# A change to a kernel

A Trainium2 kernel in raw Bass. Each change is traced through the code before it is run; then its result is given, and at the end why.

## The inputs

From the reference program:

~~~python
D_MODEL = 1024
BATCH = 1
SEQ = 512
DEPTH = 1
GRID_W = 64
CTX_LEN = 256
RMS_EPS = 1e-6
D_MIX = 2 * D_MODEL
HEAD_DIM = 64
SSD_WIDTH = D_MIX // 2
SSD_HEADS = SSD_WIDTH // HEAD_DIM
SSD_GROUPS = 4
SSD_HPG = SSD_HEADS // SSD_GROUPS
SSD_STATE = 128
SSD_CONV = 5
SSD_CHUNK = 128
SSD_CONV_DIM = SSD_WIDTH + 2 * SSD_GROUPS * SSD_STATE
HY_WIDTH = D_MIX - SSD_WIDTH
HY_HEADS = HY_WIDTH // HEAD_DIM
HY_ORDER = 2
HY_SHORT = 3
HY_EMB = 33
HY_BANDS = (HY_EMB - 1) // 2
HY_HIDDEN = 64
HY_TARGET = 1e-2
HY_FAST_DECAY = 0.3
HY_SLOW_DECAY = 1.5
HY_MAX_DECAY = math.log(HY_TARGET) / HY_FAST_DECAY
HY_MIN_DECAY = math.log(HY_TARGET) / HY_SLOW_DECAY
PEER_HEADS = 8
PEER_KEYS = 128
PEER_EXPERTS = PEER_KEYS * PEER_KEYS
PEER_TOPK = 16
PEER_DKEY = 256
PEER_BLOCK = 128
OFF_XBC = SSD_WIDTH
OFF_DT = OFF_XBC + SSD_CONV_DIM
OFF_HY = OFF_DT + 2 * SSD_HEADS
D_IN_PROJ = OFF_HY + (HY_ORDER + 1) * HY_WIDTH
DEPTH_2 = 2
ROPE_THETA = 10000.0
Q_BLOCK = 128
MLA_HEADS = 8
def setup_inputs(seed=0):
    out = dict(first_inputs(seed))
    for name, value in second_inputs(seed + 1).items():
        if name != "x":
            out[name + "_2"] = value
    return out
def setup_inputs(seed=0):
    import zlib
    import numpy as np
    out = dict(_drawn_inputs(seed))
    spreads = {}
    factors = {'ctx': 3.095,
     'norm1': 2.821,
     'ssd_conv_b': 3.69,
     'ssd_d': 8.0,
     'ssd_norm': 4.584,
     'hy_b1': 3.011,
     'hy_norm': 4.807,
     'final_norm': 2.749,
     'ctx_2': 3.59,
     'b_mod_2': 8.0,
     'ln1_g_2': 11.782,
     'ln1_b_2': 12.63,
     'ln2_g_2': 11.363,
     'ln2_b_2': 13.233,
     'ffn_conv_b_2': 38.386,
     'mla_q_norm_2': 8.0,
     'mla_w_qb_2': 7.876,
     'mla_kv_norm_2': 8.0,
     'mla_w_kvb_2': 2.805,
     'swa_sink_2': 64.0,
     'diff_lam_q1_2': 2.905,
     'diff_lam_k1_2': 5.572,
     'diff_lam_q2_2': 8.0,
     'diff_lam_k2_2': 8.0,
     'diff_subln_g_2': 64.0}
    for name, (base, spread) in spreads.items():
        noise = np.random.default_rng([zlib.crc32(name.encode()), seed]).standard_normal(out[name].shape)
        drawn = base * np.exp(spread * noise) if base else spread * noise
        out[name] = jnp.asarray(drawn.astype(out[name].dtype))
    for name, factor in factors.items():
        out[name] = (out[name] * factor).astype(out[name].dtype)
    return out
~~~

## The kernel

This version passes the check below. Parts that the changes do not touch are left out, as marked.

~~~python
import math
from contextlib import ExitStack
import numpy as np
import concourse.bass as bass
from concourse import mybir
F = mybir.dt.float32
FR = mybir.dt.float32r
U32 = mybir.dt.uint32
ALU = mybir.AluOpType
AF = mybir.ActivationFunctionType
AX = mybir.AxisListType.X
EPS = 1e-6
# ... lines 13 to 17 left out
SQ = ["ident", "ones", "le", "ge", "gt", "lt", "m256", "m1024", "m64", "m128", "iota", "r96", "r128",
# ... lines 19 to 25 left out
def v3(ap, b):
    return ap.rearrange("p (a b) -> p a b", b=b)
def v4(ap, b, c):
    return ap.rearrange("p (a b c) -> p a b c", b=b, c=c)
def bc(ap, axis, shape):
    return ap.unsqueeze(axis).to_broadcast(shape)
# ... lines 32 to 34 left out
    def up(self, *name):
        self.n += 1
        if name:
            self.name(*name)
        return self.sem, 1
    def name(self, *name):
        assert name not in self.names, name
        self.names[name] = self.n
    def at(self, *name):
        return self.sem, 1 if self.table is None else self.table[name]
# ... lines 45 to 49 left out
    def up(self):
        self.n += 16
        return self.sem, 16
    def at(self, nth=1):
        return self.sem, 16 * nth
class Eng:
    def __init__(self, e):
        self.e, self.had = e, {}
    def wait_ge(self, *counts):
        for c in counts:
            if c is None:
                continue
            if isinstance(c, list):
                self.wait_ge(*c)
                continue
            sem, n = c
            if n > self.had.get(id(sem), 0):
                self.had[id(sem)] = n
                self.e.wait_ge(sem, n)
class Blank:
    def then_inc(self, sem, n):
        return self
# ... lines 72 to 78 left out
        self.nc, self.size, self.offset, self.at, self.names = nc, size, offset, 0, {}
    def take(self, name, n, dtype=F):
        self.at += -self.at % 8
        a, self.at = self.at, self.at + n
        assert self.at <= self.size, (name, self.at, self.size)
        key = f"{name}_{a}_{n}"
        if key not in self.names:
            self.names[key] = self.nc.alloc_sbuf_tensor_at(key, [128, n], dtype, offset=self.offset + 4 * a)
        return self.names[key][:, :]
# ... lines 88 to 91 left out
        self.ap, self.table, self.use, self.user, self.prev, self.ends, self.at = ap, table, {}, [None] * 8, {}, {}, {}
    def take(self, name, n=1, among=(0, 1, 2, 3, 4, 5, 6, 7)):
        i = self.at.get(among, 0)
        i += -i % n
        if i + n > len(among):
            i = 0
        self.at[among] = (i + n) % len(among)
        ids = among[i:i + n]
        assert ids[-1] - ids[0] == n - 1 and name not in self.use, name
        self.use[name] = ids
        self.prev[name] = [self.user[b] for b in ids]
        for b in ids:
            self.user[b] = name
        return self.of(name)
# ... lines 106 to 108 left out
    def free(self, name):
        if self.table is None:
            return []
        return [c for p in self.prev[name] if p is not None for c in self.table[p]]
    def over(self, name, *counts):
        self.ends.setdefault(name, []).extend(counts)
class Ring:
# ... lines 116 to 123 left out
    def at(self, name):
        i = self.place[name]
        return self.sems[i % self.n], 16 * (i // self.n + 1)
# ... lines 127 to 129 left out
    def load(self, sp, last=None):
        while self.next < len(self.order) and (last is None or self.next <= self.place[last]):
            name, src, w, parts = self.order[self.next]
            if self.next >= self.n and self.table is not None:
                sp.wait_ge(*self.table[self.order[self.next - self.n][0]])
            sp.e.dma_start(self.of(name), src).then_inc(self.sems[self.next % self.n], 16)
            self.next += 1
class Weights:
    def __init__(self, k, tiles, slots):
# ... lines 139 to 141 left out
        for i, (name, _, _, lead, n, back) in enumerate(tiles):
            self.when[name] = []
            while due < len(tiles) and due <= i + lead:
# ... lines 145 to 151 left out
                self.when[name].append(t)
# ... lines 153 to 182 left out
        bank = k.B.take((name, s))
# ... lines 184 to 197 left out
    m.at = k.base
# ... lines 199 to 211 left out
    m.at = sprev
    k.ch, k.cl = [m.rounded("ch", 256) for _ in range(8)], [m.rounded("cl", 256) for _ in range(8)]
    k.raws, k.accs = [m.take("raw", 776) for _ in range(2)], [m.take("acc", 768) for _ in range(2)]
    m.at = k.rest
    k.f3 = v3(m.take("xin", 4096), 512)
    m.at = k.base
    k.c3 = v3(m.take("cin", 2048), 256)
    m.at = at_xl
    k.sqt, k.rstd1 = [m.take("sq1", 768) for _ in range(2)], m.take("rstd1", 768)
    m.at = at_BT
    k.mrow = m.take("mrow", 2048)
    m.at = at_small
# ... lines 224 to 232 left out
    e, P, V, A, B, R = pe.e, k.P, k.V, k.A, k.B, k.R
    pe.wait_ge(k.consts)
    for s, n in enumerate((512, 256)):
        bank = B.take(("ms1", s))
# ... lines 237 to 250 left out
    bank = B.take("modT")
# ... lines 252 to 260 left out
        bank = B.take(("xT", j), 2)
# ... lines 262 to 271 left out
    bank = B.take("dtT")
# ... lines 273 to 277 left out
def vector_inproj(k, dv):
    e, P, V, A, B, R = dv.e, k.P, k.V, k.A, k.B, k.R
# ... lines 280 to 292 left out
    e.tensor_tensor(m[:, 0:16, :], v3(B.of("modT")[:, 0:32], 2), bc(k.vec["bmod"][:, 0:16], 2, [128, 16, 2]),
# ... lines 294 to 310 left out
        bank = B.of(("xT", j))
# ... lines 312 to 372 left out
    e.tensor_tensor(v3(a, 32), v3(dt, 32), bc(AA, 1, [128, 6, 32]), ALU.mult).then_inc(*V.up("end", "inproj"))
def scalar_inproj(k, ac):
    e, P, V, A, B, R, W = ac.e, k.P, k.V, k.A, k.B, k.R, k.W
# ... lines 376 to 394 left out
    for s, (lo, hi, src, g, xh, xo) in enumerate(k.inputs1):
        for j in range(8):
            ac.wait_ge(V.at("norm1", s, j), V.at("gain1"))
            x = src[:, j, :]
            e.activation(x, x, AF.Identity, scale=g[:, j:j + 1], bias=k.mod1[:, j, s:s + 1]).then_inc(*A.up())
# ... lines 400 to 407 left out
    for j in range(16):
# ... lines 409 to 416 left out
        if j >= 12:
            e.activation(k.C3[:, j - 12, :], acc[:, 0:512], AF.Silu).then_inc(*A.up("silu1", j))
            continue
# ... lines 420 to 428 left out
    e.activation(ex, ex, AF.Exp, scale=-1.0).then_inc(*A.up("dtexp"))
# ... lines 430 to 432 left out
    e, W, G = po.e, k.W, k.G
# ... lines 434 to 449 left out
    m.at = k.rest + 5120
    k.xws = [m.take("xw", 1024) for _ in range(2)]
    m.at = k.rest
# ... lines 453 to 461 left out
def tensor_ssd(k, pe):
    e, P, V, A, G, B, S = pe.e, k.P, k.V, k.A, k.G, k.B, k.sq
# ... lines 464 to 466 left out
    for n, mk in enumerate(["le", "ge", "gt", "lt", "ones", "ones"]):
        o = b0[:, 96 * n:96 * n + 96] if n < 5 else b1[:, 0:96]
        i = mm(e, o, S[mk], k.a[:, :, 16 * (n % 2):16 * (n % 2) + 16])
# ... lines 470 to 480 left out
    for c in range(4):
        cs = slice(128 * c, 128 * c + 128)
        bank = B.take(("CB", c), 1, SIX)
# ... lines 484 to 501 left out
        for g in range(4):
            for d in range(2):
                bank = B.take(("L", c, g, d), 1, SIX)
                pe.wait_ge(G.at("aL", c, g, d), B.free(("L", c, g, d)))
                for h in range(4):
                    i = mm(e, bank[:, 128 * h:128 * h + 128], k.aL[d][:, 128 * h:128 * h + 128], S[MASKS[d][2]])
# ... lines 508 to 512 left out
        for i2 in range(2):
            bank = B.take(("yT", c, i2), 1, SIX)
            pe.wait_ge(B.free(("yT", c, i2)))
            for q in range(4):
                f = 4 * i2 + q
                i = turn_in(k, e, bank[:, 128 * q:128 * q + 128], k.ys[c % 2][:, 128 * f:128 * f + 128])
            i.then_inc(*P.up("yT", c, i2))
    P.name("end", "ssd2")
    everyone(k, pe, "ssd2")
    tensor_norms(k, pe, "ssdn", 4, 2, lambda n: k.xlflat[:, 512 * n:512 * n + 512], S["m256"])
    P.name("end", "ssd")
def vector_ssd(k, dv):
    e, P, V, A, G, B, S = dv.e, k.P, k.V, k.A, k.G, k.B, k.sq
# ... lines 526 to 530 left out
    for d, order in ORDERS:
        prev, cur = None, (0 if d == 0 else 3)
        for st, c in enumerate(order):
# ... lines 534 to 542 left out
            else:
                dv.wait_ge(V.now())
                e.tensor_tensor(v3(dst, 64), v3(Sp[:, d, prev, :], 64), bc(E5[:, 2, d, c], 2, [128, 16, 64]), ALU.mult).then_inc(*V.up())
# ... lines 546 to 551 left out
    for c in range(4):
        cs, y = slice(128 * c, 128 * c + 128), k.ys[c % 2]
        bank = B.of(("CB", c))
        dv.wait_ge(P.at("CB", c))
        for d in range(2):
            e.tensor_tensor(v3(k.CB[d], 128), v3(bank, 128), bc(S[MASKS[d][0]], 1, [128, 4, 128]), ALU.mult).then_inc(*V.up())
        B.over(("CB", c), V.now())
        dv.wait_ge(P.at("off", c, 0), c > 1 and P.at("yT", c - 2, 1) or None)
        e.tensor_tensor(v3(y, 64), v3(B.of(("off", c, 0)), 64), bc(E5[:, 0, 0, c], 2, [128, 16, 64]), ALU.mult).then_inc(*V.up())
        B.over(("off", c, 0), V.now())
        dv.wait_ge(P.at("off", c, 1))
        e.tensor_tensor(v3(tmp, 64), v3(B.of(("off", c, 1)), 64), bc(E5[:, 0, 1, c], 2, [128, 16, 64]), ALU.mult).then_inc(*V.up())
# ... lines 564 to 567 left out
        e.tensor_tensor(v3(tmp, 64), v3(k.xl3[:, c, :], 64), bc(k.row["dskip"], 2, [128, 16, 64]), ALU.mult).then_inc(*V.up())
        dv.wait_ge(V.now())
        e.tensor_tensor(y, y, tmp, ALU.add).then_inc(*V.up())
        for g in range(4):
            for d in range(2):
                M = k.M[2 * (g % 2) + d]
                dv.wait_ge(A.at("M", c, g, d))
                e.tensor_tensor(v3(M, 128), v3(M, 128), bc(k.CB[d][:, 128 * g:128 * g + 128], 1, [128, 4, 128]), ALU.mult).then_inc(*V.up("M", c, g, d))
# ... lines 576 to 578 left out
        for i2 in range(2):
            z = k.z3[:, 4 * i2:4 * i2 + 4, cs]
            dv.wait_ge(P.at("yT", c, i2))
            e.tensor_tensor(z, z, v3(B.of(("yT", c, i2)), 128), ALU.mult).then_inc(*V.up())
            B.over(("yT", c, i2), V.now())
# ... lines 584 to 592 left out
    e, P, V, A, B = ac.e, k.P, k.V, k.A, k.B
# ... lines 594 to 612 left out
def pool_ssd(k, po):
    e, P, V, A, G, S = po.e, k.P, k.V, k.A, k.G, k.sq
    everyone(k, po, "inproj")
    n = 0
    for d, order in ORDERS:
        po.wait_ge(V.at("wd", d))
        for st, c in enumerate(order):
# ... lines 620 to 622 left out
            e.tensor_tensor(v3(xw, 64), v3(xs, 64), bc(k.wd4[:, d, c], 2, [128, 16, 64]), ALU.mult).then_inc(*G.up("xw", d, st))
# ... lines 624 to 627 left out
    for c in range(4):
        po.wait_ge(P.at("yb", c - 1, 3) if c else None)
        for d in range(2):
            e.tensor_tensor(v3(k.xd[d], 64), v3(k.xl3[:, c, :], 64), bc(k.dt[:, c, 16 * d:16 * d + 16], 2, [128, 16, 64]), ALU.mult).then_inc(*G.up("xd", c, d))
        for g in range(4):
            for d in range(2):
                h0 = 16 * d + 4 * g
                po.wait_ge(P.at("L", *divmod(4 * c + g - 1, 4), d) if c or g else None)
                e.tensor_tensor(v3(k.aL[d], 128), bc(S[MASKS[d][1]], 1, [128, 4, 128]), bc(k.a[:, c, h0:h0 + 4], 2, [128, 4, 128]),
# ... lines 637 to 643 left out
        bank = k.B.take((key, g))
# ... lines 645 to 649 left out
def scalar_norms(k, ac, key, groups, tiles, x, sq, out, ready=None):
# ... lines 651 to 671 left out
    m.at = k.base + 12288
# ... lines 673 to 681 left out
    m.at = top
# ... lines 683 to 687 left out
    m.at = k.base + 4096
# ... lines 689 to 693 left out
def tensor_hyena(k, pe):
    e, P, V, A, G, B, R = pe.e, k.P, k.V, k.A, k.G, k.B, k.R
# ... lines 696 to 714 left out
        bank = B.take(("dir", n))
# ... lines 716 to 728 left out
    for n, (hf, od) in enumerate(ORDER_HY):
        pe.wait_ge(G.at("fold", n, 1))
        for ft in range(4):
            fs = slice(128 * ft, 128 * ft + 128)
            for part, Mx, x in ((0, k.KC, k.fE), (1, k.KS, k.fO)):
# ... lines 734 to 736 left out
                pairs = [(Mx[:, tt, fs], x[:, o + tt, :]) for tt in range(2)]
                if part and ft == 0:
                    pairs += [(k.NY[:, tt, :], k.fE[:, tt, :]) for tt in range(2)]
                for i2, (w, x2) in enumerate(pairs):
                    i = mm(e, bank, w, x2, i2 == 0, i2 == len(pairs) - 1)
# ... lines 742 to 748 left out
        for ft in range(4):
            fs = slice(128 * ft, 128 * ft + 128)
            for part, Mx in ((0, k.HC), (1, k.HS)):
# ... lines 752 to 754 left out
                for tt in range(2):
                    i = mm(e, bank, Mx[:, tt, fs], k.ut[:, o + tt, :], tt == 0, tt == 1)
# ... lines 757 to 759 left out
        for j in range(4):
# ... lines 761 to 763 left out
            for half, (fc, fs) in enumerate((((0, 1), (2, 3)), ((2, 3), (0, 1)))):
                pairs = [(k.he[:, ft, js], k.IC[:, ft, :]) for ft in fc] + [(k.ho[:, ft, js], k.IS[:, ft, :]) for ft in fs]
                for i2, (w, x2) in enumerate(pairs):
                    i = mm(e, bank[:, 256 * half:256 * half + 256], w, x2, i2 == 0, i2 == 3)
# ... lines 768 to 772 left out
    e, P, V, A, G, B, R = dv.e, k.P, k.V, k.A, k.G, k.B, k.R
# ... lines 774 to 881 left out
    e, P, V, A, G, B, W = ac.e, k.P, k.V, k.A, k.G, k.B, k.W
# ... lines 883 to 914 left out
    e, P, V, A, G, B, W = po.e, k.P, k.V, k.A, k.G, k.B, k.W
# ... lines 916 to 939 left out
        if n < 3:
            filters(n + 1)
    G.name("end", "hyena")
def lay_out(k):
    k.mem.at = k.base + 8192
    k.h = v3(k.mem.take("h", 4096), 512)
def tensor_out(k, pe):
    e, P, B, R = pe.e, k.P, k.B, k.R
    everyone(k, pe, "hyena")
    for j in range(8):
        bank = B.take(("out", j))
        pe.wait_ge(B.free(("out", j)))
        for i2 in range(2):
            w, x = R.of(("wout", j, i2)), (k.z3, k.x2)[i2]
            pe.wait_ge(R.at(("wout", j, i2)))
            for q in range(8):
                i = mm(e, bank, w[:, 128 * q:128 * q + 128], x[:, q, :], i2 == 0 and q == 0, i2 == 1 and q == 7)
            i.then_inc(*P.up("out", j, i2))
            R.over(("wout", j, i2), P.now())
    P.name("end", "out")
def vector_out(k, dv):
    e, P, V, B = dv.e, k.P, k.V, k.B
    everyone(k, dv, "hyena")
    dv.wait_ge(k.xin[0].at(2))
    for j in range(8):
        dv.wait_ge(P.at("out", j, 1))
        e.scalar_tensor_tensor(out=k.h[:, j, :], in0=B.of(("out", j)), scalar=k.mod1[:, 16 + j, 0:1], in1=k.h[:, j, :],
                               op0=ALU.mult, op1=ALU.add).then_inc(*V.up("h", j))
        B.over(("out", j), V.now())
    V.name("end", "out")
def scalar_out(k, ac):
    everyone(k, ac, "hyena")
    k.A.name("end", "out")
def pool_out(k, po):
    everyone(k, po, "hyena")
    po.e.dma_start(k.h, k.d["xT"]).then_inc(*k.xin[0].up())
    k.G.name("end", "out")
NO, EARLY = 4, 6
def lay_peer(k):
    m = k.mem
    m.at = k.base
    k.pfh, k.pfl = [m.rounded("pfh", 512) for _ in range(8)], [m.rounded("pfl", 512) for _ in range(8)]
    m.at = low = k.base + 12288
    k.psq = [m.take("psq", 512) for _ in range(2)]
    k.prstd, k.pg2 = m.take("prstd", 512), m.take("pg2", 8)
    k.pft = [m.take("pft", 512) for _ in range(8)]
    m.at = low
    k.EG = [m.take("EG", 512) for _ in range(3)]
    k.kt = m.take("kt", 256)
    at1 = m.at
    k.qs = [m.take("qs", 512) for _ in range(2)]
    k.sc = [m.take("sc", 512) for _ in range(3)]
    k.s2 = [m.take("s2", 512) for _ in range(2)]
    m.at += 512
    k.val, k.idx = v3(m.take("val", 1024), 256), v3(m.take("idx", 1024, U32), 256)
    k.fidx = v3(m.take("fidx", 1024), 256)
    k.cand, k.oh = m.take("cand", 2048), m.take("oh", 2048)
# ... lines 997 to 1002 stand in the diff
    m.at = at2
    k.gl0 = [m.take("gl0", 512) for _ in range(EARLY)]
    k.stage = [m.take("stage", 4096) for _ in range(2)]
    m.at = low
    k.Ah, k.Al = [m.rounded("Ah", 512) for _ in range(4)], [m.rounded("Al", 512) for _ in range(4)]
    k.gl, k.pr = [m.take("gl", 512) for _ in range(3)], [m.take("pr", 512) for _ in range(3)]
    k.Gb = [m.take("Gb", 2048) for _ in range(2)]
    k.cb2 = [m.take("crow", 1024) for _ in range(2)]
    k.junk = m.take("junk", 1024)
    m.at = low
    k.fsq = [m.take("fsq", 512) for _ in range(2)]
    k.frstd = m.take("frstd", 512)
def tensor_route(k, pe):
    e, P, V, A, G, B = pe.e, k.P, k.V, k.A, k.G, k.B
    everyone(k, pe, "out")
    bank = B.take("ms2")
    pe.wait_ge(B.free("ms2"))
    for j in range(8):
        pe.wait_ge(A.at("sq2", j))
        mm(e, bank, k.sq["m1024"], k.psq[j % 2], j == 0, j == 7).then_inc(*P.up("sq2", j))
    P.name("end", "norm2")
    everyone(k, pe, "norm2")
    def scores(n):
        bank = B.take(("sc", n))
        pe.wait_ge(A.at("qs", n), k.ktl.at(), B.free(("sc", n)))
        for tt in range(4):
            i = mm(e, bank[:, 128 * tt:128 * tt + 128], k.qs[n % 2][:, 128 * tt:128 * tt + 128], k.kt[:, 128 * (n % 2):128 * (n % 2) + 128])
        i.then_inc(*P.up("sc", n))
    for n in range(16):
        project(k, pe, ("wq", n), k.px, SEG1)
        if n:
            scores(n - 1)
    scores(15)
    P.name("end", "top")
    for n in range(EARLY):
        project(k, pe, ("U", n), k.px, SEG1)
    everyone(k, pe, "top")
    def choose(tt):
        bank = B.take(("eg", tt), 1, (7,))
        pe.wait_ge(V.at("esel", tt), V.at("gate", tt), B.free(("eg", tt)))
        for i2, src in enumerate((k.esel[:, 0:128], k.esel[:, 128:256], k.gate)):
            i = turn_in(k, e, bank[:, 128 * i2:128 * i2 + 128], src)
        i.then_inc(*P.up("eg", tt))
    choose(0)
# ... lines 1047 to 1056 stand in the diff
            choose(tt + 1)
# ... lines 1058 to 1067 stand in the diff
    e, V = dv.e, k.V
    for a, v, x, tmp in groups:
        e.max(v[:, 0:8], a).then_inc(*V.up())
    dv.wait_ge(V.now())
    for a, v, x, tmp in groups:
        e.match_replace(tmp, v[:, 0:8], a, LOW).then_inc(*V.up())
    for a, v, x, tmp in groups:
        e.max_index(x[:, 0:8], v[:, 0:8], a).then_inc(*V.up())
    dv.wait_ge(V.now())
    for a, v, x, tmp in groups:
        e.max(v[:, 8:16], tmp).then_inc(*V.up())
    dv.wait_ge(V.now())
    for a, v, x, tmp in groups:
        e.max_index(x[:, 8:16], v[:, 8:16], tmp).then_inc(*V.up())
def vector_route(k, dv):
    e, P, V, A, G, B, S = dv.e, k.P, k.V, k.A, k.G, k.B, k.sq
    everyone(k, dv, "out")
    m, h = k.mod1, k.h
    e.scalar_tensor_tensor(out=k.pg2, in0=m[:, 32:40, 0], scalar=1.0, in1=k.vec["norm2"], op0=ALU.add, op1=ALU.mult).then_inc(*V.up())
    r = k.prstd
    dv.wait_ge(P.at("sq2", 7))
    e.tensor_scalar(r, B.of("ms2"), EPS, None, ALU.add).then_inc(*V.up("ms2"))
    B.over("ms2", V.now())
    dv.wait_ge(A.at("sqrt2"))
    e.reciprocal(r, r).then_inc(*V.up())
    dv.wait_ge(V.now())
    for j in range(8):
        e.tensor_tensor(k.pft[j], h[:, j, :], r, ALU.mult).then_inc(*V.up("norm2", j))
    for j in range(8):
        dv.wait_ge(A.at("f2", j))
        e.tensor_tensor(k.pfl[j], k.pft[j], k.pfh[j].bitcast(F), ALU.subtract).then_inc(*V.up("f2", j))
    V.name("end", "norm2")
    everyone(k, dv, "norm2")
    for n in range(16):
        dv.wait_ge(A.at("sc", n))
        top16(k, dv, [(k.sc[n % 3][:, 128 * tt:128 * tt + 128], k.val[:, tt, 16 * n:16 * n + 16], k.idx[:, tt, 16 * n:16 * n + 16],
                       k.s2[n % 2][:, 128 * tt:128 * tt + 128]) for tt in range(4)])
        V.name("top", n)
    dv.wait_ge(V.now())
    e.tensor_copy(k.fidx, k.idx).then_inc(*V.up())
    V.name("end", "top")
    everyone(k, dv, "top")
    def choose(tt):
        v4_ = k.val[:, tt, :].rearrange("p (h s k) -> p h s k", h=8, s=2)
        f4 = k.fidx[:, tt, :].rearrange("p (h s k) -> p h s k", h=8, s=2)
        for hd in range(8):
            c = k.cand[:, 256 * hd:256 * hd + 256]
            e.tensor_tensor(v3(c, 16), bc(v4_[:, hd, 0, :], 2, [128, 16, 16]), bc(v4_[:, hd, 1, :], 1, [128, 16, 16]), ALU.add).then_inc(*V.up())
# ... lines 1116 to 1124 left out
            for c, v, x, tmp in half:
                e.match_replace(tmp, v[:, 0:8], c, LOW).then_inc(*V.up())
            yield
            for c, v, x, tmp in half:
                e.max_index(x[:, 0:8], v[:, 0:8], c).then_inc(*V.up())
            yield
            dv.wait_ge(V.now())
            for c, v, x, tmp in half:
                e.max(v[:, 8:16], tmp).then_inc(*V.up())
            yield
            dv.wait_ge(V.now())
            for c, v, x, tmp in half:
                e.max_index(x[:, 8:16], v[:, 8:16], tmp).then_inc(*V.up())
            yield
        b3, g3 = v3(k.best, 16), v3(k.gate, 16)
        dv.wait_ge(V.now(), P.at("eg", tt - 1) if tt else None)
        e.tensor_tensor(g3, b3, b3[:, :, 0:1].to_broadcast([128, 8, 16]), ALU.subtract).then_inc(*V.up("best", tt))
        o4 = v4(k.oh, 16, 16)
        for s in range(2):
            if s == 0:
                e.tensor_scalar(k.hiU, k.ci, 4, None, ALU.logical_shift_right).then_inc(*V.up())
            else:
                e.tensor_scalar(k.hiU, k.ci, 15, None, ALU.bitwise_and).then_inc(*V.up())
            dv.wait_ge(V.now())
            e.tensor_copy(k.hiF, k.hiU).then_inc(*V.up())
            dv.wait_ge(V.now())
            e.tensor_tensor(o4, bc(v3(k.hiF, 16), 3, [128, 8, 16, 16]),
                            k.row["i16"].unsqueeze(1).unsqueeze(1).to_broadcast([128, 8, 16, 16]), ALU.is_equal).then_inc(*V.up())
            yield
            dv.wait_ge(V.now())
            e.tensor_tensor(o4, o4, bc(f4[:, :, s, :], 2, [128, 8, 16, 16]), ALU.mult).then_inc(*V.up())
            yield
            dv.wait_ge(V.now())
            e.tensor_reduce(k.esel[:, 128 * s:128 * s + 128], v3(k.oh, 16), AX, ALU.add).then_inc(*V.up())
            yield
        V.name("esel", tt)
        dv.wait_ge(A.at("gexp", tt))
        e.tensor_reduce(k.mx, g3, AX, ALU.add).then_inc(*V.up())
        dv.wait_ge(V.now())
        e.reciprocal(k.mx, k.mx).then_inc(*V.up())
        dv.wait_ge(V.now())
        e.tensor_tensor(g3, g3, bc(k.mx, 2, [128, 8, 16]), ALU.mult).then_inc(*V.up("gate", tt))
    def chosen(tt):
        dv.wait_ge(P.at("eg", tt))
# ... lines 1169 to 1174 stand in the diff
        pass
    chosen(0)
    dv.wait_ge(V.now())
    for u in range(128):
        tt, n = u // 32, u % NO
        if u % 32 == 0:
            nxt = choose(tt + 1) if tt < 3 else iter(())
            dv.wait_ge(V.at("EG", tt))
# ... lines 1183 to 1195 stand in the diff
    V.name("end", "route")
def scalar_route(k, ac):
    e, P, V, A, B, W = ac.e, k.P, k.V, k.A, k.B, k.W
    everyone(k, ac, "out")
    for j in range(8):
        ac.wait_ge(P.at("sq2", j - 2) if j > 1 else None)
        e.square(k.psq[j % 2], k.h[:, j, :]).then_inc(*A.up("sq2", j))
    r = k.prstd
    ac.wait_ge(V.at("ms2"))
    e.activation(r, r, AF.Sqrt).then_inc(*A.up("sqrt2"))
    for j in range(8):
        x = k.pft[j]
        ac.wait_ge(V.at("norm2", j))
        e.activation(x, x, AF.Identity, scale=k.pg2[:, j:j + 1], bias=k.mod1[:, 24 + j, 0:1]).then_inc(*A.up())
        ac.wait_ge(A.now())
        e.copy(k.pfh[j], x).then_inc(*A.up("f2", j))
    A.name("end", "norm2")
    everyone(k, ac, "norm2")
    def scores(n):
        ac.wait_ge(P.at("sc", n), V.at("top", n - 3) if n > 2 else None)
        e.copy(k.sc[n % 3], B.of(("sc", n))).then_inc(*A.up("sc", n))
        B.over(("sc", n), A.now())
    for n in range(16):
        W.hi(ac, ("wq", n))
        ac.wait_ge(P.at(("wq", n), 0), P.at("sc", n - 2) if n > 1 else None)
        e.copy(k.qs[n % 2], B.of((("wq", n), 0))).then_inc(*A.up("qs", n))
        B.over((("wq", n), 0), A.now())
        if n:
            scores(n - 1)
    scores(15)
    A.name("end", "top")
    for n in range(EARLY):
        W.hi(ac, ("U", n))
        ac.wait_ge(P.at(("U", n), 0))
        e.activation(k.gl0[n], B.of((("U", n), 0)), AF.Gelu).then_inc(*A.up("gelu", n))
        B.over((("U", n), 0), A.now())
    everyone(k, ac, "top")
    def choose(tt):
        ac.wait_ge(V.at("best", tt))
# ... lines 1235 to 1252 stand in the diff
        ac.wait_ge(P.at("sp", u), k.stl[ch % 2].at(ch // 2) if ch > 1 else None)
        e.copy(sg[:, :, 4 * q:4 * q + 4], B.of(("sp", u)).rearrange("p (t e) -> p e t", e=128)).then_inc(*A.up("sp", u))
        B.over(("sp", u), A.now())
    choose(0)
    for u in range(128):
        gates(u)
        if u > 1:
            spread(u - 2)
        if u % 32 == 18 and u < 96:
            choose(u // 32 + 1)
    spread(126)
    spread(127)
    A.name("end", "route")
def pool_route(k, po):
    e, P, V, G, W, S = po.e, k.P, k.V, k.G, k.W, k.sq
    everyone(k, po, "out")
    G.name("end", "norm2")
    everyone(k, po, "norm2")
    e.dma_start(k.kt, k.d["subkeys"]).then_inc(*k.ktl.up())
    for n in range(16):
        W.lo(po, ("wq", n))
    G.name("end", "top")
    for n in range(EARLY):
        W.lo(po, ("U", n))
# ... lines 1277 to 1289 stand in the diff
    return [n for n in (2 * gi + 2, 2 * gi + 3) if AHEAD <= n < 128]
def gelus(k, n):
    return k.gl0[n] if n < EARLY else k.gl[(n - EARLY) % 3]
def tensor_experts(k, pe):
    e, P, V, A, G, B, W = pe.e, k.P, k.V, k.A, k.G, k.B, k.W
    everyone(k, pe, "route")
    def down(gi):
        ns = (2 * gi, 2 * gi + 1)
        ws = [W.pair(("V", n)) for n in ns]
        pe.wait_ge([W.split(("V", n)) for n in ns], V.at("A", ns[1]))
        for j in range(8):
            bank = B.take(("down", gi, j))
            pe.wait_ge(B.free(("down", gi, j)))
            js = slice(128 * j, 128 * j + 128)
            for i2, n in enumerate(ns):
                i = trio(e, bank, (ws[i2][0][:, js], ws[i2][1][:, js]), (k.Ah[n % 4], k.Al[n % 4]), i2 == 0, i2 == 1)
            i.then_inc(*P.up("down", gi, j))
        for n in ns:
            P.name("used", ("V", n))
    for n in range(EARLY, AHEAD):
        project(k, pe, ("U", n), k.px, SEG1)
    for gi in range(NG):
        for n in ups(gi):
            project(k, pe, ("U", n), k.px, SEG1)
        down(gi)
    P.name("end", "experts")
    everyone(k, pe, "experts")
    bank = B.take("ms3")
    pe.wait_ge(B.free("ms3"))
    for j in range(8):
        pe.wait_ge(A.at("sq3", j))
        mm(e, bank, k.sq["m1024"], k.fsq[j % 2], j == 0, j == 7).then_inc(*P.up("sq3", j))
    P.name("end", "first")
def vector_experts(k, dv):
    e, P, V, A, B, R = dv.e, k.P, k.V, k.A, k.B, k.R
    everyone(k, dv, "route")
    dv.wait_ge(k.stl[0].at(8), k.stl[1].at(8))
    h, m = k.h, k.mod1
    def up(n):
        b = n // 4
        G4 = k.Gb[b % 2].rearrange("p (c e t) -> p c e t", c=16, e=4)
        x, y = gelus(k, n), k.pr[n % 3]
        dv.wait_ge(A.at("gelu", n), k.Gl[b % 2].at(b // 2 + 1))
        e.tensor_tensor(v3(y, 32), v3(x, 32), G4[:, :, n % 4, :], ALU.mult).then_inc(*V.up("act", n))
        dv.wait_ge(A.at("Ah", n), P.at("used", ("V", n - 4)) if n > 3 else None)
        e.tensor_tensor(k.Al[n % 4], y, k.Ah[n % 4].bitcast(F), ALU.subtract).then_inc(*V.up("A", n))
# ... lines 1336 to 1341 left out
    def mods(t):
# ... lines 1343 to 1345 left out
        both = 48 if i == 0 else 16
        if j < 48:
            w = R.of(("wmod2", i, j))
            dv.wait_ge(R.at(("wmod2", i, j)), A.at("crow2", 1))
            if j < both:
# ... lines 1351 to 1356 left out
        for s in range(2):
            n = 48 if s == 0 else both
# ... lines 1359 to 1382 left out
    e, P, V, A, B, W = ac.e, k.P, k.V, k.A, k.B, k.W
# ... lines 1384 to 1387 left out
    def up(n):
        W.hi(ac, ("U", n))
        ac.wait_ge(P.at(("U", n), 0), V.at("A", n - 3) if n - 3 >= EARLY else None)
        e.activation(gelus(k, n), B.of((("U", n), 0)), AF.Gelu).then_inc(*A.up("gelu", n))
        B.over((("U", n), 0), A.now())
# ... lines 1393 to 1419 left out
    e, G, W = po.e, k.G, k.W
# ... lines 1421 to 1434 left out
    m.at = k.base
# ... lines 1436 to 1448 left out
def scalar_affine(k, ac, key, m, j0, segs, tmp, fh, ready):
    e, A, n = ac.e, k.A, segs[-1][1]
    ac.wait_ge(k.V.at(key, "one"))
    for j in range(8):
        x = tmp[j % 2][:, 0:n]
        ac.wait_ge(ready(j), k.V.at(key, "f", j - 2) if j > 1 else None)
        for s, (a, b) in enumerate(segs):
            e.activation(x[:, a:b], k.X[:, j, a:b], AF.Identity, scale=k.ones16[:, 8 * s + j:8 * s + j + 1], bias=m[:, j0 + j, s:s + 1]).then_inc(*A.up())
# ... lines 1457 to 1466 left out
        bank = k.B.of((key, "mean", s))
# ... lines 1468 to 1481 left out
    e, V, B = dv.e, k.V, k.B
# ... lines 1483 to 1498 left out
    e, A, n = ac.e, k.A, segs[-1][1]
# ... lines 1500 to 1506 left out
    e, V = dv.e, k.V
# ... lines 1508 to 1534 left out
        bank = k.B.take((name, s), 1, among)
# ... lines 1536 to 1543 left out
    e, V, B = dv.e, k.V, k.B
# ... lines 1545 to 1560 left out
def lay_feed(k):
    m = k.mem
    k.ff = []
    for n in (768, 512):
        m.at = k.top
# ... lines 1566 to 1569 left out
        k.ff.append(f)
def tensor_feed(k, pe, i, segs, before, after):
    e, P, V, A, B, W, f = pe.e, k.P, k.V, k.A, k.B, k.W, k.ff[i]
# ... lines 1573 to 1575 left out
    def up(gi):
        for j in (2 * gi, 2 * gi + 1):
            project_in(k, pe, ("gate", i, j), fx, segs, None if j else (lambda q: V.at(key, "f", q)), EIGHT)
            project_in(k, pe, ("up", i, j), fx, segs, None, EIGHT)
    def down(gi):
# ... lines 1581 to 1587 left out
        for q in range(8):
            qs = slice(128 * q, 128 * q + 128)
            for s, (a, b) in enumerate(segs):
                bank = B.take((key, "down", gi, q, s), 1, among)
                pe.wait_ge(B.free((key, "down", gi, q, s)))
                for i2, j in enumerate(js):
                    ins = trio(e, bank[:, 0:b - a], (ws[i2][0][:, qs], ws[i2][1][:, qs]), (f.hh[j % 4][:, a:b], f.hl[j % 4][:, a:b]), i2 == 0, i2 == 1)
# ... lines 1595 to 1610 left out
    e, P, V, A, G, B, f = dv.e, k.P, k.V, k.A, k.G, k.B, k.ff[i]
# ... lines 1612 to 1620 left out
    def up(gi):
        for j in (2 * gi, 2 * gi + 1):
            raw, acc, x = f.raws[j % 2], f.accs[j % 2], f.hid[j % 2]
            w = k.vec["fcw"][:, 66 * i + 3 * j:66 * i + 3 * j + 3]
            dv.wait_ge(A.at(key, "raw", j))
            for base, (a, b) in zip((1, 517), segs):
                o, w0 = acc[:, a:b], b - a
                e.tensor_scalar(o, raw[:, base:base + w0], w[:, 0:1], k.vec["fcb"][:, 22 * i + j:22 * i + j + 1], ALU.mult, ALU.add).then_inc(*V.up())
                for q in (1, 2):
                    dv.wait_ge(V.now())
                    e.scalar_tensor_tensor(out=o, in0=raw[:, base + q:base + q + w0], scalar=w[:, q:q + 1], in1=o, op0=ALU.mult, op1=ALU.add).then_inc(*V.up())
            V.name(key, "conv", j)
            dv.wait_ge(A.at(key, "silu", j))
            for s, (a, b) in enumerate(segs):
                dv.wait_ge(P.at(("up", i, j), s))
                e.tensor_tensor(x[:, a:b], acc[:, a:b], B.of((("up", i, j), s))[:, 0:b - a], ALU.mult).then_inc(*V.up())
                B.over((("up", i, j), s), V.now())
            V.name(key, "hid", j)
            dv.wait_ge(A.at(key, "hh", j), P.at("used", ("down", i, j - 4)) if j > 3 else None)
            e.tensor_tensor(f.hl[j % 4], x, f.hh[j % 4].bitcast(F), ALU.subtract).then_inc(*V.up(key, "hl", j))
# ... lines 1641 to 1656 left out
    e, P, V, A, G, B, W, f = ac.e, k.P, k.V, k.A, k.G, k.B, k.W, k.ff[i]
# ... lines 1658 to 1661 left out
    def up(gi):
        for j in (2 * gi, 2 * gi + 1):
            raw, acc, x = f.raws[j % 2], f.accs[j % 2], f.hid[j % 2]
            if j:
                W.hi(ac, ("gate", i, j))
            for s, (off, (a, b)) in enumerate(zip((2, 518), segs)):
                ac.wait_ge(P.at(("gate", i, j), s), V.at(key, "conv", j - 2) if j > 1 else G.at(key, "raw"))
                e.copy(raw[:, off:off + b - a], B.of((("gate", i, j), s))[:, 0:b - a]).then_inc(*A.up())
                B.over((("gate", i, j), s), A.now())
            A.name(key, "raw", j)
            ac.wait_ge(V.at(key, "conv", j))
            e.activation(acc, acc, AF.Silu).then_inc(*A.up(key, "silu", j))
            W.hi(ac, ("up", i, j))
            ac.wait_ge(V.at(key, "hid", j), P.at("used", ("down", i, j - 4)) if j > 3 else None)
            e.copy(f.hh[j % 4], x).then_inc(*A.up(key, "hh", j))
# ... lines 1677 to 1687 left out
    e, G, W, f = po.e, k.G, k.W, k.ff[i]
# ... lines 1689 to 1695 left out
    def up(gi):
        for j in (2 * gi, 2 * gi + 1):
            if j:
                W.lo(po, ("gate", i, j))
            W.lo(po, ("up", i, j))
# ... lines 1701 to 1709 left out
class Unit:
    def __init__(self, pieces, scale, vals, out, masks=(), sink=None):
        self.pieces, self.scale, self.vals, self.masks, self.sink = pieces, scale, vals, masks, sink
# ... lines 1713 to 1716 left out
        self.key, self.units, self.P, self.P2, self.PT, self.st = key, units, P, P2, PT, st
# ... lines 1718 to 1724 left out
def tensor_attend(k, pe, at, ready, prepare=None):
    e, P, V, A, B, key = pe.e, k.P, k.V, k.A, k.B, at.key
# ... lines 1727 to 1738 left out
        bank = B.take((key, "pt", i), 1 if u.n <= 512 else 2, SIX)
# ... lines 1740 to 1763 left out
def vector_attend(k, dv, at, prepare=None):
    e, P, V, A, B, key = dv.e, k.P, k.V, k.A, k.B, at.key
    N, nP, ns = len(at.units), len(at.P), len(at.st)
    def largest(i):
        u = at.units[i]
        for w, pieces in enumerate(u.pieces):
# ... lines 1770 to 1777 left out
            if u.sink is not None:
                e.tensor_scalar(s[:, 0:1], s[:, 0:1], u.scale, u.sink, ALU.mult, ALU.max).then_inc(*V.up())
                dv.wait_ge(V.now())
                e.tensor_scalar(s[:, 0:1], s[:, 0:1], -1.0, None, ALU.mult).then_inc(*V.up(key, "m", i, w))
            else:
                e.tensor_scalar(s[:, 0:1], s[:, 0:1], -u.scale, None, ALU.mult).then_inc(*V.up(key, "m", i, w))
# ... lines 1784 to 1828 left out
def scalar_attend(k, ac, at, prepare=None):
    e, P, V, A, B, key = ac.e, k.P, k.V, k.A, k.B, at.key
    N, nP = len(at.units), len(at.P)
    def exps(i):
        u = at.units[i]
        for w in range(at.two):
# ... lines 1835 to 1839 left out
            e.activation(p[:, 0:u.n], B.of((key, "s", i, w))[:, 0:u.n], AF.Exp, scale=u.scale, bias=s[:, 0:1], accum_out=s[:, 1:2]).then_inc(*A.up())
            B.over((key, "s", i, w), A.now())
            if u.sink is not None:
                e.activation(s[:, 2:3], u.sink, AF.Exp, bias=s[:, 0:1]).then_inc(*A.up())
# ... lines 1844 to 1867 left out
    bank = k.B.take(("rot", name), 1, among)
    pe.wait_ge(count, k.B.free(("rot", name)))
    mm(pe.e, bank[0:p, :], k.sq[rot][0:p, 0:p], x).then_inc(*k.P.up("rot", name))
def vector_rotate(k, dv, name, sin, tmp, before, p=128):
# ... lines 1872 to 1874 left out
def pool_rotate(k, po, name, x, cos, tmp, p=128):
    e, G = po.e, k.G
# ... lines 1877 to 1881 left out
def lay_even(k):
    m, f = k.mem, Kernel()
    k.ev = f
    m.at = k.top
# ... lines 1886 to 1891 left out
    f.P = [m.take("P", 768) for _ in range(3)]
# ... lines 1893 to 1897 left out
    for h in range(8):
        q, kk, p0 = f.qb[h % 2], f.kb[h % 2], 64 * (h % 2)
        vals = [f.Vm[:, c, 64 * h:64 * h + 64] for c in range(6)]
        for qt in range(6):
# ... lines 1902 to 1904 left out
            units.append(Unit([pieces], 96 ** -0.5, vals if lat else vals[4:],
                              (o, p0, 64, 128 * (qt % 4), 512 if lat else 256, (h, lat), qt in (3, 5))))
    for i in range(4):
        for kv in range(2):
# ... lines 1909 to 1911 left out
            for qt in range(6):
                ql = f.qs[ps, i, 128 * qt:128 * qt + 128]
                pieces, tiles, masks = [(ql, f.ks[ps, 512:768], 0, 256)], [4, 5], []
                if qt < 4:
                    lo, hi = max(qt - 1, 0), min(qt + 1, 3)
                    pieces.append((ql, f.ks[ps, 128 * lo:128 * lo + 256], 256, 256))
                    if hi - lo == 2:
                        pieces.append((ql, f.ks[ps, 128 * hi:128 * hi + 128], 512, 128))
                    tiles += range(lo, hi + 1)
                    if qt > 0:
                        masks.append((256, "bandlo"))
                    if qt < 3:
                        masks.append((256 + 128 * (hi - lo), "bandhi"))
                o = tuple(x[4 + i][ps, 0:512] if qt < 4 else x[4 + i][ps, 512:768] for x in (f.fh, f.fl))
                units.append(Unit([pieces], 0.125, [f.Vs[:, c, p0:p0 + 64] for c in tiles],
                                  (o, p0, 64, 128 * (qt % 4), 512 if qt < 4 else 256, ("w", i, kv, qt < 4), qt in (3, 5)), masks, sk))
    f.at = Attention("eva", units, f.P, (), f.PT, k.st)
# ... lines 1929 to 1954 left out
def evacuate(k, ac, name, out, p=128, segs=SEG2, split=True):
# ... lines 1956 to 1961 left out
def tensor_even(k, pe):
    e, P, V, A, G, B, W, f = pe.e, k.P, k.V, k.A, k.G, k.B, k.W, k.ev
# ... lines 1964 to 1974 left out
        bank = B.take(("Vm", c))
# ... lines 1976 to 1985 left out
        bank = B.take(("Vs", c))
# ... lines 1987 to 1994 left out
    def prepare(h):
        w = k.R.of(("wqb", h))
        pe.wait_ge(k.R.at(("wqb", h)))
        for s, (a, b) in enumerate(SEG2):
            bank = B.take(("qb", h, s), 1, SIX)
            pe.wait_ge(B.free(("qb", h, s)))
            for i2 in range(2):
                i = mm(e, bank[0:96, 0:b - a], w[:, 96 * i2:96 * i2 + 96], f.qa[:, i2, a:b], i2 == 0, i2 == 1)
# ... lines 2003 to 2017 left out
    e, P, V, A, G, B, f, m = dv.e, k.P, k.V, k.A, k.G, k.B, k.ev, k.mods2[0]
# ... lines 2019 to 2029 left out
    before = G.at("rot", "kr")
    for j in range(4):
        vector_rotate(k, dv, ("qs", j), f.s128, f.tmp, before)
        before = G.at("rot", ("qs", j))
# ... lines 2034 to 2047 left out
    e, P, V, A, G, B, W, f, m = ac.e, k.P, k.V, k.A, k.G, k.B, k.W, k.ev, k.mods2[0]
# ... lines 2049 to 2090 left out
    e, W, G, f = po.e, k.W, k.G, k.ev
# ... lines 2092 to 2115 left out
def lay_odd(k):
    m, f = k.mem, Kernel()
    k.od = f
    m.at = k.top + -k.top % 8
# ... lines 2120 to 2128 left out
    m.at = low
    f.O = v3(m.take("O", 4096), 512)
    f.P, f.P2 = [m.take("Pd", 768) for _ in range(3)], [m.take("Pe", 768) for _ in range(2)]
    f.PT = [m.take("PTd", 768) for _ in range(2)]
    at_o = m.at
    m.at = at_v
    f.oh = [m.rounded("oh_", 512) for _ in range(8)]
    f.ol = [m.rounded("ol", 512) for _ in range(4)]
    m.at = at_o
    f.ol += [m.rounded("ol", 512) for _ in range(4)]
    units = []
    for h in range(8):
        for qt in range(4):
            pieces = []
            for s in range(2):
                ps = slice(64 * s, 64 * s + 64)
                ql = f.q[ps, h, 128 * qt:128 * qt + 128]
                pieces.append([(ql, f.k[ps, h, 0:512], 0, 512), (ql, f.k[ps, h, 512:768], 512, 256)])
            units.append(Unit(pieces, 0.125, [f.Vd[:, c, 128 * h:128 * h + 128] for c in range(6)],
                              (f.O[:, h, :], 0, 128, 128 * qt, 512, h, qt == 3)))
    f.at = Attention("oda", units, f.P, f.P2, f.PT, k.st)
def tensor_odd(k, pe):
    e, P, V, A, G, B, W, f = pe.e, k.P, k.V, k.A, k.G, k.B, k.W, k.od
# ... lines 2152 to 2157 left out
    for hf in range(2):
# ... lines 2159 to 2161 left out
        for kq in range(4):
# ... lines 2163 to 2165 left out
            for c in range(6):
                cs = slice(128 * c, 128 * c + 128)
                for i2 in range(2):
                    q = 2 * kq + i2
                    i = trio(e, B.of(("Vd", hf, c)), (f.fh[q][:, cs], f.fl[q][:, cs]), tuple(w[:, 512 * i2:512 * i2 + 512] for w in (hi, lo)), q == 0, q == 7)
# ... lines 2171 to 2181 left out
    e, P, V, A, G, B, f, m = dv.e, k.P, k.V, k.A, k.G, k.B, k.od, k.mods2[1]
# ... lines 2183 to 2197 left out
    before = k.rope1l.at()
    for j in range(16):
        vector_rotate(k, dv, ("d", j), f.rope[:, 512:1024], f.tmp, before)
        before = G.at("rot", ("d", j))
# ... lines 2202 to 2215 left out
    e, P, V, A, G, B, W, f, m = ac.e, k.P, k.V, k.A, k.G, k.B, k.W, k.od, k.mods2[1]
# ... lines 2217 to 2248 left out
    e, W, G, f = po.e, k.W, k.G, k.od
# ... lines 2250 to 2276 left out
def _constants():
# ... lines 2278 to 2280 left out
    sq = {"ident": j == l, "ones": j >= 0 * l, "le": j <= l, "ge": j >= l, "gt": j > l, "lt": j < l}
    sq = {k: (v + 0 * l).astype(f32) for k, v in sq.items()}
    sq["ones"][:] = 1
# ... lines 2284 to 2287 left out
    sq["iota"] = np.broadcast_to(l, (128, 128)).astype(f32)
# ... lines 2289 to 2321 left out
    at = np.concatenate([low[:128], high[:128], low[128:], high[128:]])
# ... lines 2323 to 2336 left out
        ar, ac = row[:, None] * fr, col[:, None] * fr
# ... lines 2338 to 2342 left out
    r96c = np.concatenate([np.ones((64, 512), f32), c32, z])
# ... lines 2344 to 2427 left out
    def up(gi):
        t = []
        for j in (2 * gi, 2 * gi + 1):
            t += [(("gate", i, j), d["wgate"][22 * i + j], 1024, 4, 6, 0), (("up", i, j), d["wup"][22 * i + j], 1024, 4, 6, 0)]
        return t
# ... lines 2433 to 2437 left out
def load_order(d, W, tiles):
# ... lines 2439 to 2442 left out
    def raw(name, s, w=1024, parts=128):
        order.append((name, s, w, parts))
# ... lines 2445 to 2486 left out
    at = [t[0] for t in tiles].index(("about", 0))
# ... lines 2488 to 2538 left out
def sync_program(k, sp):
    e, R, W, A, V, gd = sp.e, k.R, k.W, k.A, k.V, k.d["gates"]
    R.load(sp, ("U", AHEAD - 1))
    for ch in range(16):
        sp.wait_ge(A.at("sp", 8 * ch + 7))
        e.dma_start(gd[ch], k.stage[ch % 2]).then_inc(*k.stl[ch % 2].up())
    sp.wait_ge(k.stl[0].at(8), k.stl[1].at(8))
    everyone(k, sp, "route")
    for b in range(32):
        t = 4 * b - 5
        if t > 0:
            due = W.when[("U", t + 1)] if t + 1 >= AHEAD else ()
            name = ("wmod2", t // 49, min(t % 49, 47)) if t < 98 else due[-1] if due else None
            R.load(sp, name)
            sp.wait_ge(V.at("act", t))
        e.dma_start(v3(k.Gb[b % 2], 128), gd[:, :, 128 * b:128 * b + 128].rearrange("c p x -> p c x")).then_inc(*k.Gl[b % 2].up())
    R.load(sp)
    for j in range(8):
        sp.wait_ge(gained(k, "ff1", j))
        e.dma_start(k.out[:, j, :], k.X[:, j, 0:512]).then_inc(*k.outl.up())
    sp.wait_ge(k.outl.at(8))
def lay(k, nc):
# ... lines 2561 to 2564 left out
    k.sq = {n: a[:, 128 * i:128 * i + 128] for i, n in enumerate(SQ)}
    k.vec, k.row = {}, {}
    for table, names, ap in ((k.vec, VECS, b), (k.row, ROWS, c)):
        at = 0
# ... lines 2569 to 2576 left out
    m.at = 53184 - 6 * 1024
    k.raw_ring = m.take("raw_ring", 6 * 1024)
    k.pairs = []
    for s in range(8):
        m.at = 53184 - 6 * 1024 - 2048 * (s + 1)
        k.pairs.append(m.rounded("pair", 2048))
# ... lines 2583 to 2594 left out
    k.P, k.V, k.A, k.G = (Sig(sems[n], t.get(n)) for n in ("tensor_done", "vector_done", "scalar_done", "pool_done"))
    k.B = Banks(psum, t.get("banks"))
# ... lines 2597 to 2634 left out
def kernel(**inputs):
# ... lines 2636 to 2640 left out
    d["gates"] = nc.dram_tensor("gates", (16, 128, 4096), F, kind="Internal").ap()
# ... lines 2642 to 2645 left out
~~~

## The check

Each version is built for the chip and then run in the instruction-level simulator with its race detector on. The run must end, and the outputs must be finite and agree with the reference within bounds. A version can fail by a data race, a semaphore race, a deadlock, NaN or inf, wrong values, a read of memory that it has not written, or a refusal by the build. The simulator fills memory that was never written with NaN and refuses most reads of bytes that still belong to an earlier tile.

## Change 1, to the kernel above

~~~diff
--- before.py
+++ after.py
@@ -997,6 +997,8 @@
     k.best, k.ci, k.hiU, k.hiF = m.take("best", 128), m.take("ci", 128, U32), m.take("hiU", 128, U32), m.take("hiF", 128)
     k.mx, k.esel, k.gate = m.take("mx", 8), m.take("esel", 256), m.take("gate", 128)
     at2 = m.at
+    m.at = at1 + 5120
+    k.EG.append(m.take("EG", 512))
     m.at = at1
     k.o1 = [m.take("o1", 512) for _ in range(NO)]
     k.o2 = [m.take("o2", 512) for _ in range(NO)]
@@ -1047,10 +1049,10 @@
     for u in range(128):
         tt, n = u // 32, u % NO
         bank = B.take(("sp", u), 1, (0, 1, 2, 3, 4, 5, 6))
-        pe.wait_ge(B.free(("sp", u)), (V if own_o2(u) == "vector" else A).at("o2", u))
+        pe.wait_ge(B.free(("sp", u)), (V if own_o2(u) == "vector" else G).at("o2", u))
         for i2 in range(4):
             o = slice(128 * i2, 128 * i2 + 128)
-            pe.wait_ge({"both": V, "pool": G, "vector": A}[own_o1(u)].at("o1", u, i2))
+            pe.wait_ge(G.at("o1", u) if own_o1(u) == "pool" else A.at("o1", u, i2))
             i = mm(e, bank[:, o], k.o2[n][:, o], k.o1[n][:, o])
         i.then_inc(*P.up("sp", u))
         if u % 32 == 24 and tt < 3:
@@ -1058,10 +1060,10 @@
     P.name("end", "route")
 def own_o1(u):
     if u >= 96:
-        return ("pool", "both", "pool", "vector", "pool", "both", "vector")[u % 7]
-    return "vector" if u % 3 == 2 else "pool"
+        return "gates" if u % 3 == 2 else "pool"
+    return "scalar" if 13 * u % 32 < 13 else "pool"
 def own_o2(u):
-    return "scalar" if u < 96 and u % 5 in (1, 3) else "vector"
+    return "pool" if u < 96 and 13 * u % 32 < 11 else "vector"
 def marks(k, u, which):
     return k.sq["iota"].unsqueeze(1).to_broadcast([128, 4, 128]), bc(k.EG[which][:, 4 * u:4 * u + 4], 2, [128, 4, 128])
 def top16(k, dv, groups):
@@ -1169,6 +1171,7 @@
         bank = B.of(("eg", tt))
         for i in range(3):
             e.tensor_copy(k.EG[i][:, 128 * tt:128 * tt + 128], bank[:, 128 * i:128 * i + 128]).then_inc(*V.up())
+        e.tensor_scalar(k.EG[3][:, 128 * tt:128 * tt + 128], bank[:, 256:384], -1.0, None, ALU.mult).then_inc(*V.up())
         V.name("EG", tt)
         B.over(("eg", tt), V.now())
     for _ in choose(0):
@@ -1183,13 +1186,8 @@
         dv.wait_ge(P.at("sp", u - NO) if u >= NO else None)
         if own_o2(u) == "vector":
             e.tensor_tensor(v3(k.o2[n], 128), *marks(k, u, 1), ALU.is_equal).then_inc(*V.up("o2", u))
-        if own_o1(u) == "vector":
-            e.tensor_tensor(v3(k.o1[n], 128), *marks(k, u, 0), ALU.is_equal).then_inc(*V.up("o1", u))
-        if own_o1(u) == "both":
-            for i in range(4):
-                q = 4 * u + i
-                e.tensor_scalar(k.o1[n][:, 128 * i:128 * i + 128], S["iota"], k.EG[0][:, q:q + 1], k.EG[2][:, q:q + 1], ALU.is_equal,
-                                ALU.mult).then_inc(*V.up("o1", u, i))
+        if own_o1(u) != "scalar":
+            e.tensor_tensor(v3(k.o1[n], 128), *marks(k, u, 0), ALU.is_equal).then_inc(*V.up("keys", u))
         next(nxt, None)
         if u % 32 == 28 and tt < 3:
             chosen(tt + 1)
@@ -1235,18 +1233,19 @@
         e.activation(k.gate, k.gate, AF.Exp).then_inc(*A.up("gexp", tt))
     def gates(u):
         n = u % NO
-        if own_o2(u) == "scalar":
+        o = [k.o1[n][:, 128 * i:128 * i + 128] for i in range(4)]
+        q = 4 * u
+        if own_o1(u) == "scalar":
             ac.wait_ge(V.at("EG", u // 32), P.at("sp", u - NO) if u >= NO else None)
             for i in range(4):
-                o = k.o2[n][:, 128 * i:128 * i + 128]
-                e.activation(o, k.sq["iota"], AF.Abs, scale=-1.0, bias=k.EG[1][:, 4 * u + i:4 * u + i + 1]).then_inc(*A.up())
+                e.activation(o[i], k.sq["iota"], AF.Abs, scale=-1.0, bias=k.EG[0][:, q + i:q + i + 1]).then_inc(*A.up())
             ac.wait_ge(A.now())
-            e.activation(k.o2[n], k.o2[n], AF.Relu, scale=-1.0, bias=k.sq["ones"][:, 0:1]).then_inc(*A.up("o2", u))
-        if own_o1(u) == "vector":
-            ac.wait_ge(V.at("o1", u))
             for i in range(4):
-                o = k.o1[n][:, 128 * i:128 * i + 128]
-                e.activation(o, o, AF.Identity, scale=k.EG[2][:, 4 * u + i:4 * u + i + 1]).then_inc(*A.up("o1", u, i))
+                e.activation(o[i], o[i], AF.Relu, scale=k.EG[3][:, q + i:q + i + 1], bias=k.EG[2][:, q + i:q + i + 1]).then_inc(*A.up("o1", u, i))
+        if own_o1(u) == "gates":
+            ac.wait_ge(V.at("keys", u))
+            for i in range(4):
+                e.activation(o[i], o[i], AF.Identity, scale=k.EG[2][:, q + i:q + i + 1]).then_inc(*A.up("o1", u, i))
     def spread(u):
         ch, q = u // 8, u % 8
         sg = v3(k.stage[ch % 2], 32)
@@ -1277,13 +1276,16 @@
     everyone(k, po, "top")
     for u in range(128):
         n = u % NO
-        if own_o1(u) != "pool":
-            continue
-        po.wait_ge(V.at("EG", u // 32), P.at("sp", u - NO) if u >= NO else None)
-        for i in range(4):
-            q = 4 * u + i
-            e.tensor_scalar(k.o1[n][:, 128 * i:128 * i + 128], S["iota"], k.EG[0][:, q:q + 1], k.EG[2][:, q:q + 1], ALU.is_equal,
-                            ALU.mult).then_inc(*G.up("o1", u, i))
+        if own_o2(u) == "pool":
+            po.wait_ge(V.at("EG", u // 32), P.at("sp", u - NO) if u >= NO else None)
+            for i in range(4):
+                q = 4 * u + i
+                e.tensor_scalar(k.o2[n][:, 128 * i:128 * i + 128], S["iota"], k.EG[1][:, q:q + 1], None, ALU.is_equal).then_inc(*G.up())
+            G.name("o2", u)
+        if own_o1(u) == "pool":
+            po.wait_ge(V.at("keys", u))
+            x = v3(k.o1[n], 128)
+            e.tensor_tensor(x, x, bc(k.EG[2][:, 4 * u:4 * u + 4], 2, [128, 4, 128]), ALU.mult).then_inc(*G.up("o1", u))
     G.name("end", "route")
 NG, AHEAD = 64, 9
 def ups(gi):
~~~

### Trace

1. Hunks in order.
- `lay_peer`: a fourth `EG` of 512 words at `at1 + 5120`, then `m.at = at1` as before.
- `tensor_route`: the o2 wait picks V or G. The o1 wait picks `G.at("o1", u)` or `A.at("o1", u, i2)`.
- `own_o1`, `own_o2`: new shares. o1 goes to scalar, pool or gates; o2 goes to pool or vector.
- `chosen`: a fourth write, `EG[3]` = -1 times `bank[:, 256:384]`.
- `vector_route` loop: o1 keys are written when the owner is not scalar, named `("keys", u)`. The old "vector" and "both" branches go.
- `scalar_route.gates`: Abs and Relu now build o1 with the gate folded in. "gates" scales in place.
- `pool_route`: builds o2 in four instructions, or multiplies o1 in place.

2. Space under `EG[3]`. From `at1`: qs takes 1024, sc 1536, s2 1024, so 3584; `m.at += 512` gives 4096. val is 4096..5120, idx 5120..6144, fidx 6144..7168. `EG[3]` is therefore 5120..5632, the front half of idx. o1 and o2 take 8 x 512 = 4096, ending where val begins, so they do not touch it. All sizes are multiples of 8, so `take` adds no padding. The name `EG_{a}_512` has a new address, so it does not collide with the first three.

3. Is idx still live when `EG[3]` is written? idx is written in `top16` and read by `e.tensor_copy(k.fidx, k.idx)`. Of `k.val`, `k.idx` and `k.fidx` the printed part of `choose` reads `k.val` and `k.fidx` only; some lines of it (1116 to 1124) are left out, and the index output there is used later as `k.ci`. The first `EG[3]` write is in `chosen(0)`, on the same engine as the copy, after the whole of `choose(0)` with its many `dv.wait_ge(V.now())`. Those waits order the copy before the write. The later layout from `low` belongs to the experts, behind `everyone(k, ..., "route")`.

4. The write itself: VectorE reads one PSUM input and writes fp32 SBUF, which is legal. `turn_in` filled columns 256..383 from `k.gate` before `P.up("eg", tt)`, and `chosen` waits on that. `V.name("EG", tt)` and `B.over` both come after the fourth write, so neither the readers nor the bank's next user get ahead of it.

5. Do shares and names agree? For u < 96, let r = 13u % 32.
- u=0: r=0, o1 scalar, o2 pool.
- u=1: r=13, o1 pool, o2 vector.
- u=4: r=20, pool and vector.
- u=5: r=1, scalar and pool.
- u=50: r=10, scalar and pool.
- r=11 or 12: scalar and vector.
- u=96: 96%3=0, pool and vector. u=98: gates and vector. u=127: 127%3=1, pool and vector.

PE asks G for o2 only when pool has it, and pool names it with `G.name("o2", u)` after its four increments. For o1, pool raises `("o1", u)`, while scalar and gates both raise `("o1", u, i)` for i 0..3. Pool and gates wait for `("keys", u)`, raised whenever the owner is not scalar. Every name waited for exists, and no remaining printed wait uses `A.at("o2", u)` or `V.at("o1", ...)`.

6. Buffer reuse, n = u % 4. Vector waits `P.at("sp", u - NO)` before o2 and keys. Scalar building o1 waits for the same count, and pool building o2 does too. Pool's multiply has only `V.at("keys", u)`, but the keys write itself came after sp u-4, so the multiply is ordered behind those matmuls. Example u=1 to u=5: pool multiplies `o1[1]`, PE reads it for sp 1, and scalar's Abs for u=5 waits for sp 1. At u=127 vector waits sp 123, writes keys, and pool multiplies. No two engines write one buffer unordered.

7. Pool's read of `EG[2]` without an EG wait: does keys cover it? Vector waits on `V.at("EG", tt)` at u % 32 == 0 before any keys of that group, so keys implies EG. Later `chosen` calls write another 128 columns. The in-place multiply stays on each Q7 core's own partitions; the Trainium skill's GPSIMD page warns only of partitions a different core wrote. Pool touches SBUF alone, and its one-scalar `tensor_scalar` has an fp32 [128,1] pointer.

8. Values. Abs gives |EG0 - iota| = d, an integer. Then Relu(-gate*d + gate): for d=0 it is gate, for d=1 exactly 0, for d>1 negative, hence 0. The gates are normalised exponentials, so positive. The ACTIVATE order is scale, then bias, as the skill's ScalarE page states. `ac.wait_ge(A.now())` stands between Abs and the in-place Relu. For the other owners, is_equal gives 0 or 1, times gate. The matmul operands keep their roles. No factor is missing: the old "pool" form also multiplied by `EG[2]`.

9. Can the new waits form a cycle? Ordinary step u: scalar needs sp u-4 or keys u, and vector needs sp u-4; both rest on smaller u. Scalar does gates(u) before spread(u-2), and the seven banks need spread u-7 only.

10. The delicate spot is scalar's `choose` at u % 32 == 18, which waits for `("best", tt+1)`. Scalar has issued gates to 18. The next scalar-owned u is 20 (r=4), since 19 has r=23, so sp 20 is blocked and vector may run through step 23. Before the change u=20 was already blocked (20%3 == 2). In the next groups the old code blocked at 51 and 83, the new one at 52 and 84. So vector gets at least as far as before, and best is reached if it was reached before.

11. The opposite side: vector may stop at `A.at("gexp", tt)` inside its generator. Scalar must arrive at 18 first, which needs sp 16, hence vector's step 16 (r=16, keys and o2). The old code needed V's o1 at 17, at 50 (18 in its group) and at 80. The new need is 16, 48, 80, never later. PE's `choose(tt + 1)` after sp 24 lets vector run through step 28, as before. No cycle found.

12. Weighing. Names, reuse waits, layout and arithmetic close. The riskiest new access is `EG[3]` laid over idx; it is closed by `e.tensor_copy(k.fidx, k.idx)` preceding `chosen(0)` on the same engine with waits between. The left-out lines 1116 to 1124 remain a small doubt. The forecast is that the version passes.

Verdict before the run: it passes the check (chance of passing: 90 in 100).

### Result

The version passed the check. It also gave the right result on a Trainium2 chip.

## Why change 1 passed

A near version read memory that it had not written, or went out of bounds:

~~~text
RuntimeError: Attempt to read data for sbuf tensor pair_40896_2048_60 (id: 17) accessed memory that's potentially conflicting with
  - stage_37144_4096_229 (line 86, 
~~~

From that version to this one:

~~~diff
--- before.py
+++ after.py
@@ -985,5 +985,5 @@
     k.pft = [m.take("pft", 512) for _ in range(8)]
     m.at = low
-    k.EG = [m.take("EG", 512) for _ in range(4)]
+    k.EG = [m.take("EG", 512) for _ in range(3)]
     k.kt = m.take("kt", 256)
     at1 = m.at
@@ -998,4 +998,6 @@
     k.mx, k.esel, k.gate = m.take("mx", 8), m.take("esel", 256), m.take("gate", 128)
     at2 = m.at
+    m.at = at1 + 5120
+    k.EG.append(m.take("EG", 512))
     m.at = at1
     k.o1 = [m.take("o1", 512) for _ in range(NO)]
~~~

The easiest thing to break is the space above `stage`. The fourth `EG` is taken only after `at2 = m.at`, at `at1 + 5120`, and then `m.at = at1` resets the cursor. So `at1`, `at2`, `gl0` and `stage` stay where they were. The rule comes from the code's layout and from the message.

The near version took four `EG` at `low`, which pushed everything after them up by 512 words. Its message names `pair_40896_2048` against `stage_37144_4096`. That stage ends at 41240, which is 344 words inside the pair slot, and `53184 - 6 * 1024 - 2048 * (s + 1)` gives 40896 for s = 2. Without the 512 words the same tile is 36632..40728 and stops 168 words short. It is likely the second `stage`, because a further one above it would still cover the pair.

The borrowed words are the front half of `idx`. `e.tensor_copy(k.fidx, k.idx)` reads them earlier on VectorE, and the printed `dv.wait_ge(V.now())` lines of `choose(0)` stand before `chosen(0)` writes `EG[3]`. The new o1 and o2 hand-offs are ordered by `("keys", u)`, `("EG", tt)`, `P.at("sp", u - NO)` and PE's own waits for `("o2", u)` and for `("o1", u)` or `("o1", u, i2)`.

The trace in hindsight. The forecast was right. Steps 2 and 3 decided it: 1024 + 1536 + 1024 + 512 = 4096, then val, then idx at 5120, read before `EG[3]` is written. Step 2 looked only below, at o1, o2 and idx. It did not say that `at2` was saved before the new take, or how near `stage` comes to the pair slots, which is what the near version broke. Steps 3, 10 and 11 rested partly on left-out lines of `choose`. The result settles step 12's doubt about them, for the simulated schedule, and shows no deadlock over `gexp` or `best`. The reported chip run also gave the right result.

To carry over. When a buffer is added to a hand-laid cursor, recompute the end of every later buffer against fixed tiles above it. If it borrows old space instead, find the last read and the last write of those words and the wait or explicit drain that orders each before the first new write.
